# A change to a kernel

A Trainium2 kernel in Tile. Each change is traced through the code before it is run; then its result is given, and at the end why.

## The inputs

From the reference program:

~~~python
D_MODEL = 1024
BATCH = 1
SEQ = 2048
DEPTH = 1
MLSTM_HEADS = 4
MLSTM_HEAD_DIM = 128
MLSTM_WIDTH = MLSTM_HEADS * MLSTM_HEAD_DIM
MLSTM_CHUNK = 128
N_GATES = 4 * MLSTM_HEADS
MLA_HEADS = 4
QK_NOPE = 128
QK_ROPE = 64
V_HEAD = 128
Q_LORA = 256
KV_LORA = 128
MLA_WIDTH = MLA_HEADS * V_HEAD
Q_BLOCK = 128
ROPE_THETA = 10000.0
D_MIX = MLSTM_WIDTH + MLA_WIDTH
OFF_Q = 0
OFF_K = OFF_Q + MLSTM_WIDTH
OFF_V = OFF_K + MLSTM_WIDTH
OFF_O = OFF_V + MLSTM_WIDTH
OFF_G = OFF_O + MLSTM_WIDTH
OFF_CQ = OFF_G + N_GATES
OFF_CKV = OFF_CQ + Q_LORA
OFF_KR = OFF_CKV + KV_LORA
IN_COLS = OFF_KR + QK_ROPE
D_FF = 2816
CONV_WIDTH = 3
PLE_DIM = 256
EPS = 1e-6
kernel_name = 'hybrid_mlstm_mla_convffn_block'
_drawn_inputs = setup_inputs
def setup_inputs(seed: int = 0) -> dict:
    key = jax.random.key(seed)
    ks = jax.random.split(key, 24)
    f32 = jnp.float32
    def nrm(k, shape, scale):
        return jax.random.normal(k, shape, f32) * scale
    def gain(k, shape):
        return 1.0 + 0.02 * jax.random.normal(k, shape, f32)
    gate_i = nrm(ks[4], (DEPTH, 2, MLSTM_HEADS), 0.1)
    gate_f = jnp.linspace(3.0, 6.0, MLSTM_HEADS, dtype=f32) + nrm(ks[5], (DEPTH, 2, MLSTM_HEADS), 0.1)
    b_gates = jnp.stack([gate_i, gate_f], axis=2).reshape(DEPTH, N_GATES)
    return {
        'x': nrm(ks[0], (BATCH, SEQ, D_MODEL), 1.0),
        'p': nrm(ks[1], (DEPTH, BATCH, SEQ, PLE_DIM), 1.0),
        'ln_mix_g': gain(ks[2], (DEPTH, D_MODEL)),
        'w_in': nrm(ks[3], (DEPTH, D_MODEL, IN_COLS), D_MODEL ** -0.5),
        'b_gates': b_gates,
        'conv_qk_w': nrm(ks[6], (DEPTH, CONV_WIDTH, 2 * MLSTM_WIDTH), CONV_WIDTH ** -0.5),
        'conv_qk_b': nrm(ks[7], (DEPTH, 2 * MLSTM_WIDTH), 0.02),
        'mlstm_norm_g': gain(ks[8], (DEPTH, MLSTM_WIDTH)),
        'q_norm_g': gain(ks[9], (DEPTH, Q_LORA)),
        'w_uq': nrm(ks[10], (DEPTH, Q_LORA, MLA_HEADS * (QK_NOPE + QK_ROPE)), Q_LORA ** -0.5),
        'kv_norm_g': gain(ks[11], (DEPTH, KV_LORA)),
        'w_ukv': nrm(ks[12], (DEPTH, KV_LORA, MLA_HEADS * (QK_NOPE + V_HEAD)), KV_LORA ** -0.5),
        'w_out': nrm(ks[13], (DEPTH, D_MIX, D_MODEL), D_MIX ** -0.5),
        'ln_ffn_g': gain(ks[14], (DEPTH, D_MODEL)),
        'w_up': nrm(ks[15], (DEPTH, D_MODEL, 2 * D_FF), D_MODEL ** -0.5),
        'conv_ffn_w': nrm(ks[16], (DEPTH, CONV_WIDTH, 2 * D_FF), CONV_WIDTH ** -0.5),
        'conv_ffn_b': nrm(ks[17], (DEPTH, 2 * D_FF), 0.02),
        'w_down': nrm(ks[18], (DEPTH, D_FF, D_MODEL), D_FF ** -0.5),
        'ple_norm_g': gain(ks[19], (DEPTH, D_MODEL)),
        'w_ple_gate': nrm(ks[20], (DEPTH, D_MODEL, D_MODEL), D_MODEL ** -0.5),
        'w_ple_proj': nrm(ks[21], (DEPTH, PLE_DIM, D_MODEL), PLE_DIM ** -0.5),
        'ple_post_g': gain(ks[22], (DEPTH, D_MODEL)),
        'final_g': gain(ks[23], (D_MODEL,)),
    }
def setup_inputs(seed=0):
    import zlib
    import numpy as np
    out = dict(_drawn_inputs(seed))
    spreads = {}
    factors = {'ln_mix_g': 4.211,
     'conv_qk_b': 64.0,
     'mlstm_norm_g': 31.963,
     'q_norm_g': 8.0,
     'kv_norm_g': 8.0,
     'ln_ffn_g': 4.344,
     'conv_ffn_b': 4.432,
     'ple_norm_g': 64.0,
     'ple_post_g': 56.512,
     'final_g': 8.462}
    for name, (base, spread) in spreads.items():
        noise = np.random.default_rng([zlib.crc32(name.encode()), seed]).standard_normal(out[name].shape)
        drawn = base * np.exp(spread * noise) if base else spread * noise
        out[name] = __import__('jax').numpy.asarray(drawn.astype(out[name].dtype))
    for name, factor in factors.items():
        out[name] = (out[name] * factor).astype(out[name].dtype)
    return out
~~~

## The kernel

This version passes the check below. Parts that the changes do not touch are left out, as marked.

~~~python
from contextlib import ExitStack
import itertools
from itertools import chain
import concourse.bass as bass
import concourse.tile as tile
from concourse import mybir
from concourse.masks import make_identity
from concourse._compat import with_exitstack
F32 = mybir.dt.float32
F32R = mybir.dt.float32r
BF16 = mybir.dt.bfloat16
AF = mybir.ActivationFunctionType
# ... lines 13 to 16 left out
P = 128
S = 2048
D = 1024
KT = D // P
NT = S // P
NH = 4
W_IN_COLS = 2512
OFF_K = 512
OFF_V = 1024
OFF_O = 1536
OFF_R = 2048
NREST = W_IN_COLS - OFF_R
DFF = 2816
NC2 = DFF // P
# ... lines 31 to 37 stand in the diff
def pause(n):
    for _ in range(n):
        yield
def _f(ap):
    return ap.bitcast(F32)
def _rot(kind, idx):
    idx = list(idx)
# ... lines 45 to 48 left out
class Block:
    def __init__(self, ctx, tc, d):
# ... lines 51 to 54 left out
        self.cst = ctx.enter_context(tc.tile_pool(name="cst", bufs=1))
        self.sm1 = ctx.enter_context(tc.tile_pool(name="sm1", bufs=1))
# ... lines 57 to 59 left out
        self.ident = self.cst.tile([P, P], F32, name="ident")
        make_identity(nc, self.ident)
        self.nhalf = self.cst.tile([P, 8], F32, name="nhalf")
        nc.vector.memset(self.nhalf, -0.5)
        self.gt = self.cst.tile([P, 16, 16], F32, name="gt")
        self.raw, self.ops, self.p1tag = {}, {}, None
# ... lines 66 to 73 left out
        self.wo_d = dt([NH, P, D], F32, name="wo_d")
# ... lines 75 to 77 left out
        self.r_d = dt([S], F32, name="r_d")
# ... lines 79 to 88 left out
    def at(self, tag, shape, dt=F32, name=None):
        pool = {"x": self.px, "w": self.pw}.get(tag[0], self.place)
        return pool.tile(shape, dt, name=name or f"pl_{tag}", tag=tag)
    def stat(self, n, name):
        t = self.smp.tile([P, 1 if n == 1 else 8], F32, name=name, tag="c1" if n == 1 else "c8")
        return t[:, 0:n]
    def split(self, src, hi, lo, act=True, sub=None):
        nc = self.nc
        if act:
            nc.scalar.copy(hi, src)
        else:
            nc.vector.tensor_copy(hi, src)
        (sub or nc.vector).tensor_tensor(lo, src, _f(hi), op=ALU.subtract)
    def split_g(self, src, g, hi, lo):
        nc = self.nc
        nc.scalar.activation(hi, src, AF.Copy, scale=g)
        nc.vector.scalar_tensor_tensor(lo, src, g, _f(hi), op0=ALU.mult, op1=ALU.subtract)
    def mm3(self, out, lh, ll, rh, rl, first, last, more=False):
# ... lines 107 to 109 left out
        mm(out, lh, rh, start=False, stop=last)
    def rsq(self, ssq, n, inv, r=None):
        nc = self.nc
        t = self.stat(n, "rsm")
        nc.gpsimd.tensor_scalar(t, ssq, inv, EPS, op0=ALU.mult, op1=ALU.add)
        r = self.stat(n, "rsr") if r is None else r
        nc.gpsimd.tensor_tensor(r, t, self.nhalf[:, :n], op=ALU.pow)
        return r
    def row_bcast(self, tile_, ap, n):
        self.nc.sync.dma_start(tile_, ap.unsqueeze(0).broadcast_to([P, n]))
        return tile_
    def run(self, out):
# ... lines 122 to 126 left out
        pools(left, "left", ("sc", 4))
        pools(right, "right", ("tr", 2), ("pv", 1), ("ml", 1))
# ... lines 129 to 136 left out
        left.close()
    def bank(self, shape=None, name="bk"):
        return self.psc.tile(shape or [P, 512], F32, name=name, tag="sc")
    def tbank(self, shape=None, name="tb"):
        return self.ptr.tile(shape or [P, 4, P], F32, name=name, tag="tr")
    def in_proj(self):
# ... lines 143 to 148 stand in the diff
            x = xs.pop(st)
            for kt in range(KT):
                self.mm3(ps[:, :NREST], x[:, 0, kt], x[:, 1, kt], ws[kt][:, 0, :NREST], ws[kt][:, 1, :NREST],
                         kt == 0, kt == KT - 1)
            return ps
# ... lines 154 to 178 stand in the diff
                if kt % 2 == 0:
                    raws.append(self.at(f"w{8 + kt // 2}", [P, 2, 512], name="wraw"))
                xr.append(self.at(f"t{kt}", [P, 512], name="x_c"))
                if kt < 2:
                    nc.sync.dma_start(raws[0][:, kt, :NREST], w_in[0, :, kt, OFF_R:OFF_R + NREST])
                    if kt == 0:
                        nc.scalar.dma_start(gcol, d["g_turned"])
# ... lines 186 to 188 left out
            ps = [self.bank() for _ in range(4)]
            acc = self.at("u2", [P, 512], name="x_a")
            for kt in range(KT):
# ... lines 192 to 195 left out
                self.split_g(raws[kt // 2][:, kt % 2, :NREST], gcol[:, kt:kt + 1], w[:, 0, :NREST], w[:, 1, :NREST])
                self.split(xr[kt], x[:, 0], x[:, 1])
                ws.append(w)
                for n, (a, e) in enumerate(((0, 0), (1, 0), (0, 1))):
                    for st in range(4):
                        nc.tensor.matmul(ps[st][:, :NREST], x[:, a, st * P:(st + 1) * P], w[:, e, :NREST],
                                         start=kt == 0 and n == 0, stop=kt == KT - 1 and n == 2)
                if kt:
                    sq = self.at(f"u{kt % 2}", [P, 512], name="x_q")
                    nc.scalar.activation(sq, xr[kt], AF.Square)
                    tt(acc, acc, sq, op=ALU.add)
# ... lines 207 to 214 stand in the diff
            rs = self.at(f"t{st % 2}", [P, 448], name="rs")
            nc.scalar.activation(rs, ps[:, 16:NREST], AF.Copy, scale=rx)
            sc = self.at(next(srot), [P, 6, 32], name="sc6")
            nc.sync.dma_start(sc[:, 0:2], d["rope"][st * P:(st + 1) * P])
            nn = self.at(f"t{2 + st % 3}", [P, 512], name="nn")
            ssq = self.stat(2, "ssq2")
# ... lines 221 to 243 stand in the diff
        ones = self.cst.tile([P, 4], F32, name="ones")
        nc.vector.memset(ones, 1.0)
# ... lines 246 to 252 stand in the diff
        def vo_load(k):
            r = vraw[k] = self.at(f"x{(4, 5, 8, 9)[k]}", [P, 4, 512], name="vr")
            for i in range(2):
                kt = k + 4 * i
                nc.sync.dma_start(r[:, 2 * i:2 * i + 2].rearrange("p a b -> p (a b)"),
                                  d["w_in"][0, kt * P:(kt + 1) * P, OFF_V:OFF_V + 1024])
        def vo_place(n, k):
            x = self.OPX[n][k // 2]
            if x not in vplaces:
                vplaces[x] = self.at(f"x{x}", [P, 2, 2, SB], F32R, "op")
            vo[n][k] = vplaces[x][:, k % 2, 0], vplaces[x][:, k % 2, 1]
            return vo[n][k]
        def vo_sums():
            for k in range(4):
                r0, r1, r2, r3 = [vraw[k][:, i] for i in range(4)]
                g1, g2 = gcol[:, k:k + 1], gcol[:, k + 4:k + 5]
                nc.scalar.activation(r0, r0, AF.Copy, scale=g1)
                self.split(r0, *vo_place("B11", k))
                yield
                stt(r1, r1, g1, r0, op0=ALU.mult, op1=ALU.subtract)
                self.split(r1, *vo_place("T1", k))
                yield
                stt(r1, r3, g2, r1, op0=ALU.mult, op1=ALU.subtract)
                self.split(r1, *vo_place("T2", k))
                yield
                tt(r0, r1, r0, op=ALU.subtract)
                yield
        def vo_late():
# ... lines 281 to 294 stand in the diff
                yield
            for k in range(4):
                self.split_g(b22[k // 2][:, k % 2], gcol[:, k + 4:k + 5], *vo_place("B22", k))
                yield
        def load_pair(p):
            raw = []
            for e, tag in enumerate(("w12", "w13", "w0", "w1")[p % 2 * 2:p % 2 * 2 + 2]):
# ... lines 302 to 370 stand in the diff
            pass
        def prod(out, w, x, more=False):
            n = 0
            for a, lo in ((0, 0), (1, 0), (0, 1)):
                for k in range(4):
                    nc.tensor.matmul(out, w[a][:, k * P:(k + 1) * P], vo[x][k][lo], start=not more and n == 0,
                                     stop=n == 11, skip_group_check=more)
                    n += 1
        def values(st, ps):
            t = self.at(("t5", "w7")[st % 2], [P, 512], name="vo")
            nc.vector.tensor_scalar(t, ps, rcol[:, st:st + 1], None, op0=ALU.mult)
            nc.sync.dma_start(self.v_d[st], t)
        def opens(st, t):
            nc.scalar.activation(t, t, AF.Sigmoid, scale=rcol[:, st:st + 1])
            tt(t, t, go, op=ALU.mult)
            nc.sync.dma_start(self.o_d[st], t)
        def rest_y(s):
            prod(s.y, s.ops["A22"], "T4", True)
            values(2 * s.p + 1, s.y)
        def rest_z(s):
            prod(s.z, s.ops["S4"], "B22", True)
            tt(s.c12, s.c12, s.z, op=ALU.add)
            opens(2 * s.p, s.c12)
        xh, xl = [[None] * 2 for _ in range(4)], [[None] * 2 for _ in range(4)]
        qrot = _rot("w", (13, 3, 4))
        def load_qx(c, f):
            hi, lo = [self.at(f"x{4 * c + 2 * f + e}", [P, 4, 512], F32R, f"x{'hl'[e]}{c}{f}") for e in range(2)]
            xh[c][f], xl[c][f] = hi, lo
            for i in range(2):
                ks = slice(2 * i, 2 * i + 2)
                raw = self.at(next(qrot), [P, 2, 512], name="qxr")
                nc.sync.dma_start(raw, d["x_turned"][:, 4 * f + 2 * i:4 * f + 2 * i + 2, c * 512:(c + 1) * 512])
                self.split(raw, hi[:, ks], lo[:, ks])
        urot, wrot = _rot("u", (0, 1, 2)), _rot("w", (10, 11, 6, 9))
        def load_qk(j):
            raw = self.at("w12", [P, KT, P], name="wraw")
            nc.sync.dma_start(raw, d["w_in"][0, :, j * P:(j + 1) * P].rearrange("(k p) c -> p k c", p=P))
            out = []
            for f in range(2):
                w = self.at(next(wrot), [P, 4, 2, P], F32R, "wqk")
                for k in range(4):
                    kt = 4 * f + k
                    self.split_g(raw[:, kt], gcol[:, kt:kt + 1], w[:, k, 0], w[:, k, 1])
# ... lines 414 to 421 stand in the diff
            s.z = self.tbank([P, 512], name="voz")
            if p < 2:
                nc.tensor.matmul(s.y, s.ops["A11"][0][:, 0:P], vo["B11"][0][0], start=True, stop=True)
            prod(x, s.ops["A11"], "B11")
            nc.scalar.copy(s.y, x)
            if p == last:
                load_qx(0, 0)
            prod(s.z, s.ops["S1"], "T1")
            s.p5 = self.at(("t3", "t2")[p % 2], [P, SB], name="p5")
# ... lines 431 to 438 stand in the diff
            if p == last:
                load_qx(1, 1)
# ... lines 441 to 465 stand in the diff
        load_qx(2, 1)
        for _ in gates:
            pass
        self.npair = -1
        H = S // 2
        side = chain(self.absorb(), self.q_up())
# ... lines 472 to 478 stand in the diff
        def block(j, c, bank):
            ws, h = wqk[j], c // 2
            if (j, h) not in us:
                u = us[j, h] = self.at(next(urot), [P, H + 2], name="u")
                e = h * (H + 1)
                nc.vector.memset(u[:, e:e + 1], 0.0)
            ps = bank()
            for kt in range(KT):
                f, k = divmod(kt, 4)
                self.mm3(ps, ws[f][:, k, 0], ws[f][:, k, 1], xh[c][f][:, k, :], xl[c][f][:, k, :],
                         kt == 0, kt == KT - 1)
                if kt % 2 and kt < KT - 1:
# ... lines 491 to 501 left out
        def taps(j, c):
            t = self.at(next(trot), [P, 512], name="ct")
            uu, o = us[j, c // 2], (c % 2) * 512
            nc.scalar.activation(t, uu[:, o:o + 512], AF.Identity, bias=cwt[:, 3, j:j + 1], scale=cwt[:, 0, j:j + 1])
            for tap in (1, 2):
                nc.vector.scalar_tensor_tensor(t, uu[:, o + tap:o + tap + 512], cwt[:, tap, j:j + 1], t,
# ... lines 508 to 515 left out
        with self.tc.manual_schedule(engines={mybir.EngineType.PE}):
# ... lines 517 to 598 left out
    def split_kv(self, raws, quarters):
        for i in quarters:
# ... lines 601 to 608 left out
            for e in range(2):
                sl = slice((i % 2) * 1024 + e * 512, (i % 2) * 1024 + e * 512 + 512)
                self.split(raws[i % 2][:, e * 512:e * 512 + 512], hi[:, sl], lo[:, sl])
    def absorb(self):
# ... lines 613 to 616 left out
        uk, uv = [self.at(("t4", "t5")[i], [P, NH, P], name="ukvt") for i in range(2)]
        for i, t in enumerate((uk, uv)):
            nc.sync.dma_start(t, d["w_ukv_turned"][:, i])
        self.wqr = []
        for kt in range(2):
            r = self.at(("w13", "w4")[kt], [P, 768], name="wqr")
            nc.sync.dma_start(r, d["w_uq"][0, kt * P:(kt + 1) * P, :])
            self.wqr.append(r)
        def load(h):
            r = self.at("w8", [P, D], name="wor")
# ... lines 627 to 629 left out
        yield from pause(3)
        for kt in range(2):
            ps = self.gbank([P, NH, P])
            for h in range(NH):
                mm(ps[:, h], uq[:, h, kt * P:(kt + 1) * P], uk[:, h], start=True, stop=True)
            nc.scalar.copy(self.wqr[kt].rearrange("p (h c) -> p h c", h=NH)[:, :, 0:P], ps)
            yield
        for h in range(NH):
            wh, wl = [self.at(t, [P, D], F32R, "woa") for t in ("w5", "w7")]
            self.split(raw, wh, wl)
            if h + 1 < NH:
# ... lines 641 to 647 stand in the diff
                self.mm3(ps, us[:, 0], us[:, 1], wh[:, fs], wl[:, fs], True, True)
                o = self.at(("t6", "w2")[hf], [P, 512], name="woo")
                nc.scalar.copy(o, ps)
                nc.sync.dma_start(self.wo_d[h, :, fs], o)
            yield
    def q_up(self):
        nc, d = self.nc, self.d
        wq = []
        for kt in range(2):
            w = [self.at(("w3", "w5", "w7", "w2")[2 * kt + i], [P, 768], F32R, "wq") for i in range(2)]
            self.split(self.wqr[kt], w[0], w[1])
            wq.append(w)
        rw = lambda kt, i: wq[kt][i].rearrange("p (h c) -> p h c", h=NH)[:, :, P:192]
        def load(c):
            raw = self.at("t4", [P, 2, 256], name="qraw")
# ... lines 663 to 665 left out
        for _ in range(3):
            yield
        for c in range(8):
            sl = slice(c * 256, (c + 1) * 256)
            cc = self.at("w8", [P, 2, 2, 256], F32R, "cq")
            self.split(raw, cc[:, 0], cc[:, 1])
# ... lines 672 to 680 left out
            for t in range(2):
# ... lines 682 to 688 left out
                tt = self.at("t5", [P, 4, NH, 32], name="qtt")
# ... lines 690 to 698 left out
                for i in range(2):
                    h = 2 * t + i
                    ws = slice(h * 192, h * 192 + P)
# ... lines 702 to 716 left out
    def gates(self):
# ... lines 718 to 726 left out
        V = nc.vector
# ... lines 728 to 750 left out
        pt = pbank()
# ... lines 752 to 774 left out
        pt = self.pml.tile([P, 2, 16], F32, name="gps", tag="ml")
        nc.tensor.matmul(pt, sel, mg, start=True, stop=True)
        rr = self.sm1.tile([P, 2, 16], F32, name="rr")
# ... lines 778 to 784 left out
        pt = self.pml.tile([P, 16], F32, name="gps", tag="ml")
# ... lines 786 to 789 left out
        pt = pbank()
# ... lines 791 to 797 left out
        nc.scalar.activation(em, em, AF.Exp, scale=-1.0)
# ... lines 799 to 815 left out
        pt = pbank()
        nc.tensor.transpose(pt, sb, self.ident)
        V.tensor_copy(cols["s"], pt)
    def mlstm(self):
# ... lines 820 to 871 left out
        for c in range(NT):
# ... lines 873 to 878 left out
            rows = []
# ... lines 880 to 908 left out
            sc = mbank([P, NH, P])
# ... lines 910 to 914 left out
            cst = [cf, cb]
# ... lines 916 to 943 left out
            ssq = self.stat(4, "dsq")
# ... lines 945 to 957 left out
    def attend_begin(self):
# ... lines 959 to 995 left out
        def expo(s, kb):
            if kb % 2 == 0:
                s.pe = self.at(next(prot), [P, 2, 512], name="pe")
            nc.scalar.activation(s.pe[:, kb % 2], s.banks[kb], AF.Exp, bias=s.nm, scale=ASCALE,
                                 accum_out=s.rs[:, kb:kb + 1])
# ... lines 1001 to 1005 left out
        self.steps = load_q, split_q, score_bank, start, soft, expo
# ... lines 1007 to 1020 left out
    def attend(self, side):
# ... lines 1022 to 1036 left out
        def pv(w, half):
            h, pr, pts = w.h, w.pr, w.pts
            if half == 0:
                w.ps = self.ppv.tile([P, 2, 256], F32, name="ppv", tag="pv")
# ... lines 1041 to 1054 left out
        order = "s0 E1 . s1 E2 . . t0 . s2 . E3 . t1 . s3 . . X e0 t2 . . t3 V . .".split()
        ends = "E1 t0 . E2 t1 . E3 t2 . t3 V . . . . . . . . .".split()
        rate = SIDE / (len(seq) * order.count("."))
        due = [0.0]
# ... lines 1059 to 1064 left out
        def sums(half):
# ... lines 1066 to 1073 left out
        self.o, last, self.orot = o, len(seq) - 1, _rot("t", range(6))
        for i, (h, qt) in enumerate(seq):
# ... lines 1076 to 1081 left out
            if i == last - 1:
                late = self.split_ops(("T2", "B21", "T3", "T4", "B22"))
# ... lines 1084 to 1121 left out
        for _ in side:
# ... lines 1123 to 1125 left out
        for _ in late:
            pass
    def opening(self, o):
        o.load(-8)
        ops, prep = self.split_ops(("B11", "T1")), chain(self.prep_a(-8), self.prep_b(-8))
        next(ops)
        yield from pause(3)
        for n, _ in enumerate(ops):
# ... lines 1134 to 1139 left out
        for _ in prep:
# ... lines 1141 to 1159 left out
    def osums(self):
        tt = self.nc.vector.tensor_tensor
# ... lines 1162 to 1177 left out
        self.cw = []
# ... lines 1179 to 1183 left out
    def ffn_taps(self, bank):
# ... lines 1185 to 1188 left out
        for a, cw in enumerate(self.cw):
            pc = bank[:, a * P:a * P + nct]
# ... lines 1191 to 1198 left out
    NUP = 2 * NC2
# ... lines 1200 to 1202 left out
    def sums(self):
# ... lines 1204 to 1210 left out
        kt = 8 * g + k + i // 2 * self.BLOCKS[3 + g][2]
        return self.d["w_down"][0, kt * P:(kt + 1) * P, i % 2 * SB:i % 2 * SB + SB]
    def sum4(self, src, dst, k=0, gain=None):
# ... lines 1214 to 1221 left out
        tt = nc.vector.tensor_tensor
        tt(t1, b12, b11, op=ALU.subtract)
        if gain:
            stt = nc.vector.scalar_tensor_tensor
# ... lines 1226 to 1241 left out
        kt = k + i // 2 * 4
# ... lines 1243 to 1283 left out
        for _ in range(n):
# ... lines 1285 to 1287 left out
        (blk, n, k), raw, _ = self.loaded.pop(0)
# ... lines 1289 to 1319 left out
    def down_load(self, i):
        nc = self.nc
        g, pr = divmod(i - self.NUP, 8)
# ... lines 1323 to 1334 left out
    def down_out(self, i, which=(0, 1)):
        g, pr = divmod(i - self.NUP, 8)
# ... lines 1337 to 1343 left out
        self.npair = getattr(self, "npair", -1) + 1
# ... lines 1345 to 1354 left out
        for _ in chain(self.prep_a(i), self.prep_b(i)):
            pass
    def prep_a(self, i):
        nc = self.nc
        tt = nc.vector.tensor_tensor
# ... lines 1360 to 1366 left out
        ops = self.ops[i] = {}
# ... lines 1368 to 1386 left out
    def prep_b(self, i):
        nc = self.nc
        tt = nc.vector.tensor_tensor
        b = i // NC2 if 0 <= i < self.NUP else 0
        flat = lambda t: t.rearrange("p k c -> p (k c)")
        raw, ops = self.raw.pop(i), self.ops[i]
        sg = raw[3] if b else flat(raw[0])
        if not b:
            sv, n = flat(raw[1]), sg.shape[1]
            lo, hi = slice(0, n // 2), slice(n // 2, n)
            tt(sg[:, lo], sv[:, hi], sg[:, lo], op=ALU.subtract)
            tt(sg[:, hi], sg[:, hi], sg[:, lo], op=ALU.subtract)
            yield
        ops["S2"], ops["S4"] = self.up_pair(sg)
        if 0 <= i < NC2:
            nc.sync.dma_start(self.s_d[i, 1], sg)
        yield
    def stream(self, out):
        nc = self.nc
        tt = nc.vector.tensor_tensor
        add = lambda o, a, b: tt(o, a, b, op=ALU.add)
# ... lines 1408 to 1411 left out
        class Pair:
            pass
        def prod(out, w, x, more=False, cols=slice(0, SB)):
            wh, wl = w
            ops = self.xop[x]
            first, last = not more, len(ops) - 1
            for a, lo in ((wh, 0), (wl, 0), (wh, 1)):
                for k, parts in enumerate(ops):
                    nc.tensor.matmul(out, a[:, k * P:(k + 1) * P], parts[lo][:, cols], start=first,
                                     stop=lo == 1 and k == last, skip_group_check=more)
                    first = False
        def rest_y(s):
            prod(s.y, s.ops["A22"], "T4", True)
            if s.acc:
                add(s.o[1][:, L], s.o[1][:, L], s.y)
                if s.out:
                    first.done(s, 1)
                    return
                nc.sync.dma_start(self.h2_d[2 * s.pr + 1], s.o[1])
                if s.i >= gate.first - 8:
                    gate.factor(s.o[1], 2 * s.pr + 1)
            elif s.gate:
                gate.part(s, 1, 0, s.y)
            else:
                nc.scalar.copy(s.uv[:, 2:2 + SB], s.y)
        def rest_z(s):
            prod(s.z, s.ops["S4"], "B22", True)
            if s.acc:
                add(s.o[0][:, H], s.o[0][:, H], s.z)
                if s.out:
                    first.done(s, 0)
                    return
                nc.sync.dma_start(self.h2_d[2 * s.pr], s.o[0])
                if s.i >= gate.first - 8:
                    gate.factor(s.o[0], 2 * s.pr)
            elif s.gate:
                add(s.c12, s.c12, s.z)
                gate.part(s, 0, 1, s.c12)
            else:
                add(s.ug[:, 2 + SB:2 + 2 * SB], s.ug[:, 2 + SB:2 + 2 * SB], s.z)
# ... lines 1452 to 1489 left out
        prev, n = None, blocks[-1][0] + blocks[-1][1]
        sums, wsums = self.sums(), chain(*[self.wsums(g) for g in range(3)])
        steps = {**{c: sums for c in (6, 9, 12, 15)}, **{NC2 + c: wsums for c in range(4, 15)}}
# ... lines 1493 to 1497 left out
        for i in range(blocks[0][0], n):
# ... lines 1499 to 1504 left out
            def side(at):
                bank = prev.spare if at % 2 and prev else s.spare
# ... lines 1507 to 1601 left out
            prev = s
        ET = mybir.EngineType
        with self.tc.manual_schedule(engines={ET.PE, ET.DVE, ET.Activation}):
# ... lines 1605 to 1620 left out
class Out:
    def __init__(self, b):
        self.b, self.nc, self.d = b, b.nc, b.d
        self.rot, self.tiles, self.next, self.norm = _rot("", ("w11", "u2", "u0", "u1", "w7")), None, [], {}
        self.parts = {}
    def tile(self, i, e):
        return i + 8 + 4 * e if i < -4 else 2 * i + 16 + e
    def load(self, i):
        b = self.b
        raw, self.rb = [], []
        for e in range(2):
            c = self.tile(i, e)
            raw.append(b.at(("w12", "w13", "w0", "w1")[i % 2 * 2 + e], [P, KT, P], name="yr"))
            self.nc.sync.dma_start(raw[e], b.y_d[c])
            self.rb.append(b.row_bcast(b.at(f"t{6 + e}", [P, SB], name="rb"), b.ri_d[c].rearrange("h t -> (h t)"), SB))
        b.raw[i] = raw
    def scale(self, i, e):
        a = self.b.raw[i][e][:, 4:8].rearrange("p h t -> p (h t)")
        self.nc.vector.tensor_tensor(a, a, self.rb[e], op=ALU.mult)
    def load_x(self, i, e):
        c = self.tile(i, e)
        t = self.b.at(next(self.rot), [P, D], name="xt")
        self.nc.sync.dma_start(t, self.d["x"][0, c * P:(c + 1) * P, :])
        if e == 0:
            self.next = [t]
            self.tiles = self.tiles or self.next
        else:
            self.tiles.append(t)
    def done(self, s, e):
        b, nc, t = self.b, self.nc, s.o[e]
        nc.sync.dma_start(b.h1_d[self.tile(s.i, e)], t)
        ssq = b.stat(2, "nt_s")
        for f in range(2):
            nc.scalar.activation(b.at("s2", [P, SB], BF16, "junk"), t[:, f * SB:f * SB + SB], AF.Square,
                                 accum_out=ssq[:, f:f + 1])
        s1 = b.stat(1, "nt_t")
        nc.gpsimd.tensor_tensor(s1, ssq[:, 0:1], ssq[:, 1:2], op=ALU.add)
# ... lines 1658 to 1664 stand in the diff
        xo = b.at(f"t{4 + f if i > -5 else 2 * e + f}", [P, 4, P], name="nt_o")
        pt = bank.rearrange("p (k t) -> p k t", t=P)
        for j in range(4):
            kt = f * 4 + j
            nc.tensor.transpose(pt[:, j], t[:, kt * P:(kt + 1) * P], b.ident)
        if i > -5:
            nc.scalar.copy(xo, pt)
        else:
            for j in range(4):
                nc.scalar.activation(xo[:, j], pt[:, j], AF.Copy, scale=b.g2[0][:, f * 4 + j:f * 4 + j + 1])
            self.parts[f, e] = xo
        nc.sync.dma_start(b.x2_d[:, f * 4:f * 4 + 4, c * P:(c + 1) * P], xo)
    def sum(self, i, n):
        b, p = self.b, self.parts
        o, x, y = ((p[0, 1], p[0, 1], p[0, 0]), (p[1, 1], p[1, 1], p[0, 1]), (p[0, 0], p[1, 1], p[0, 0]),
                   (p[1, 0], p[1, 0], p[1, 1]))[n]
        self.nc.vector.tensor_tensor(o, x, y, op=ALU.subtract)
        self.nc.sync.dma_start(b.t_d[0, n, :, :, (i + 8) * P:(i + 9) * P], o)
    def beside(self, s, at, bank):
# ... lines 1684 to 1693 stand in the diff
            for n in ((0,), (1,), (2, 3))[at - 4]:
                self.sum(i - 2, n)
        if (i, at) == (-8, 1):
            self.load(-7)
        if i < 0 and at == 5:
            self.load_x(i, 1)
            (self.load if i < -2 else b.up_load)(i + 2)
        if i < -1 and at == 6:
            self.load_x(i + 1, 0)
        if i < 0 and at == 7:
            self.tiles = self.next
        if (i, at) == (-7, 7):
            b.load_taps()
        if (i, at) == (-5, 6):
            b.ffn_taps(bank)
class Gate:
    def __init__(self, b, out):
# ... lines 1711 to 1713 left out
        self.late = self.whole = None
        self.hrot, self.pjrot = _rot("", ("u0", "w1", "u1", "u2")), _rot("", ("w11", "t6", "t7"))
# ... lines 1716 to 1719 left out
    def prep_p(self, st):
        b = self.b
        pt = b.at(f"s{st % 2}", [P, 2, P], name="p_t")
        self.nc.sync.dma_start(pt, self.d["p_turned"][:, :, st * P:(st + 1) * P])
        ph = b.at(f"t{4 + st % 2}", [P, 2, 2, P], F32R, "ph")
        b.split(pt, ph[:, 0], ph[:, 1])
        return ph
    def load_weights(self):
        raw = self.raw = self.b.at("x3", [P, 2, D], name="pwr")
# ... lines 1729 to 1747 left out
        nc.scalar.activation(o, ps, AF.Square, accum_out=self.ssq[:, f:f + 1])
# ... lines 1749 to 1760 left out
    def factor(self, h, st):
        b = self.b
        ssq = b.stat(1, "nt_s")
        self.nc.scalar.activation(b.at("t6", [P, D], BF16, "junk"), h, AF.Square, accum_out=ssq)
        b.rsq(ssq, 1, 1.0 / D, self.rn[:, st:st + 1])
    def turn(self, i, e, f, ps):
        b, nc = self.b, self.nc
        if f == 0:
            self.raws.setdefault(i, []).append(b.at(f"w{12 + e}", [P, KT, P], name="gwr"))
        pt, h = ps.rearrange("p (k t) -> p k t", t=P), self.ha[2 * (i - self.first) + e]
        for j in range(4):
            kt = f * 4 + j
            nc.tensor.transpose(pt[:, j], h[:, kt * P:(kt + 1) * P], b.ident)
        nc.scalar.copy(self.raws[i][e][:, f * 4:f * 4 + 4], pt)
        if e and f:
            b.raw[i] = self.raws.pop(i)
    def load_pj(self):
        for st, f in itertools.islice(self.quarters, 1):
# ... lines 1779 to 1785 left out
    def part(self, s, e, f, c, final=True):
        b, nc = self.b, self.nc
        st = 2 * s.pr + e
# ... lines 1789 to 1791 left out
        nc.scalar.activation(g, c, AF.Sigmoid, scale=self.rn[:, st:st + 1])
# ... lines 1793 to 1800 left out
        self.late = s, e, f, h
# ... lines 1802 to 1821 left out
        st = 2 * s.pr + e
# ... lines 1823 to 1826 left out
    def last(self, s, cols, ps):
        b, nc = self.b, self.nc
        st, h, pj, c = NT - 1, s.h[1], self.pj[0][2], cols.start // (SB // 2)
# ... lines 1830 to 1844 left out
    def square_half(self, s, c):
        b, nc = self.b, self.nc
        cols = slice(c * SB // 2, (c + 1) * SB // 2)
        nc.scalar.activation(b.at("s2", [P, SB], BF16, "junk")[:, cols], s.h[1][:, cols], AF.Square, scale=1.0 / 32.0,
                             accum_out=s.ends[:, c:c + 1])
# ... lines 1850 to 1858 left out
        st, h = NT - 1, s.h[1]
# ... lines 1860 to 1920 left out
def kernel(**inputs):
# ... lines 1922 to 1929 left out
    turned = lambda a: _np.ascontiguousarray(a.T.reshape(-1, P, S).transpose(1, 0, 2))
# ... lines 1931 to 1946 left out
~~~

## The check

Each version is built for the chip and then run in the instruction-level simulator with its race detector on. The run must end, and the outputs must be finite and agree with the reference within bounds. A version can fail by a data race, a semaphore race, a deadlock, NaN or inf, wrong values, a read of memory that it has not written, or a refusal by the build. The simulator fills memory that was never written with NaN and refuses most reads of bytes that still belong to an earlier tile. Tile gives a tile its slot at its first write; tiles of one tag take their slots in the order in which the code first writes them, while other ready work may be reordered; a deadlock over slots is found when the kernel is built.

## Change 1, to the kernel above

~~~diff
--- before.py
+++ after.py
@@ -31,7 +31,7 @@
 PLE = 256
 EPS = 1e-6
 SB = 512
-LAG_T, LAG_R = 1, 2
+LAG_T = 1
 SIDE = 668
 KSCALE = 128.0 ** -0.5
 ASCALE = 192.0 ** -0.5
@@ -143,6 +143,7 @@
         nc, d = self.nc, self.d
         tt, stt = nc.vector.tensor_tensor, nc.vector.scalar_tensor_tensor
         rrot, trot, srot = _rot("w", (8, 9, 11)), _rot("t", (0, 1, 3, 2)), _rot("s", range(3))
+        urot = chain((f"{u}" for _ in range(5) for u in ("u0", "u1", "t7")), ("u0", "u1"))
         w_in = d["w_in"][0].rearrange("(a b p) c -> a p b c", b=2, p=P)
         def nat(st):
             ps = self.tbank([P, 512]) if st < 6 else self.bank()
@@ -154,25 +155,16 @@
         def load_x(st):
             t = xq[st] = self.at(next(rrot), [P, KT, P], name="x_t")
             nc.sync.dma_start(t, d["x_turned"][:, :, st * P:(st + 1) * P])
-        def inv_rms(st, parts):
-            n = len(parts)
-            ps = self.pml.tile([P, n, 4], F32, name="ssp", tag="ml")
-            for i, ops in enumerate(parts):
-                for k, p in enumerate(ops):
-                    nc.tensor.matmul(ps[:, i], p, ones, start=k == 0, stop=k == len(ops) - 1)
-            t = self.stat(n, "rsm")
-            nc.vector.tensor_scalar(t, ps[:, :, 0], 1.0 / D, EPS, op0=ALU.mult, op1=ALU.add)
-            nc.gpsimd.tensor_tensor(rcol[:, st:st + n], t, self.nhalf[:, :n], op=ALU.pow)
-        def ssq_x(st, x_t):
-            sq = self.at("u2" if st % 2 or st > 13 else "w10", [P, KT, P], name="x_sq")
-            nc.scalar.activation(sq, x_t, AF.Square)
-            ss = self.at("t7", [P, 4, P], name="x_ss")
-            tt(ss, sq[:, 0:4], sq[:, 4:8], op=ALU.add)
-            tt(ss[:, 0:2], ss[:, 0:2], ss[:, 2:4], op=ALU.add)
-            inv_rms(st, [(ss[:, 0], ss[:, 1])])
-        def split_x(st, x_t):
+        def load_rows(st):
+            t = rows[st] = self.at("u2" if st % 2 else "w10", [P, D], name="x_n")
+            nc.sync.dma_start(t, d["x"][0, st * P:(st + 1) * P, :])
+        def square(st):
+            t, ss = rows.pop(st), self.stat(1, "x_ss")
+            nc.scalar.activation(t, t, AF.Square, accum_out=ss)
+            self.rsq(ss, 1, 1.0 / D, rcol[:, st:st + 1])
+        def split_x(st):
             x = xs[st] = self.at(f"x{(12, 13, 14, 15, 12, 13, 14, 15, 10, 11, 14, 15)[st - 4]}", [P, 2, KT, P], F32R, "xs")
-            self.split(x_t, x[:, 0], x[:, 1])
+            self.split(xq.pop(st), x[:, 0], x[:, 1])
         def first_block():
             raws, xr = [], []
             for kt in range(KT):
@@ -207,8 +199,8 @@
                 else:
                     nc.scalar.activation(acc, xr[0], AF.Square)
             return ps, acc
-        def rest(st, ps):
-            rx = rcol[:, st:st + 1]
+        def rest(st):
+            ps, rx = done.pop(st), rcol[:, st:st + 1]
             for i, o in ((0, st), (8, NT - 1 - st)):
                 nc.vector.scalar_tensor_tensor(self.gt[:, i:i + 8, o], ps[:, i:i + 8], rx, bg[:, i:i + 8],
                                                op0=ALU.mult, op1=ALU.add)
@@ -221,23 +213,29 @@
             nc.scalar.activation(nn[:, 0:256], rs[:, 0:256], AF.Square, scale=1.0 / 16.0, accum_out=ssq[:, 0:1])
             nc.scalar.activation(nn[:, 256:384], rs[:, 256:384], AF.Square, accum_out=ssq[:, 1:2])
             nc.gpsimd.tensor_scalar(ssq[:, 1:2], ssq[:, 1:2], 1.0 / 128, None, op0=ALU.mult)
-            r = self.rsq(ssq, 2, 1.0)
-            nc.vector.scalar_tensor_tensor(nn[:, 0:256], rs[:, 0:256], r[:, 0:1], gn[:, 0:256], op0=ALU.mult, op1=ALU.mult)
-            nc.vector.scalar_tensor_tensor(nn[:, 256:384], rs[:, 256:384], r[:, 1:2], gn[:, 256:384], op0=ALU.mult, op1=ALU.mult)
+            part.append((st, rs, sc, nn, self.rsq(ssq, 2, 1.0)))
+        def normed():
+            st, rs, sc, nn, r = part.pop(0)
+            x12 = rs[:, 384:448].rearrange("p (a c) -> p a c", a=2)
+            for a in range(2):
+                tt(sc[:, 2 + 2 * a:4 + 2 * a], x12, sc[:, a:a + 1].broadcast_to([P, 2, 32]), op=ALU.mult)
+            tt(nn[:, 384:416], sc[:, 2], sc[:, 5], op=ALU.subtract)
+            tt(nn[:, 416:448], sc[:, 3], sc[:, 4], op=ALU.add)
+            nc.vector.tensor_copy(nn[:, 448:512], nn[:, 384:448])
+            stt(nn[:, 0:256], rs[:, 0:256], r[:, 0:1], gn[:, 0:256], op0=ALU.mult, op1=ALU.mult)
+            stt(nn[:, 256:384], rs[:, 256:384], r[:, 1:2], gn[:, 256:384], op0=ALU.mult, op1=ALU.mult)
             nc.sync.dma_start(self.vv_d[:, st], nn[:, 256:384])
-            turn, x12 = nc.gpsimd.tensor_tensor, rs[:, 384:448].rearrange("p (a c) -> p a c", a=2)
-            for a in range(2):
-                turn(sc[:, 2 + 2 * a:4 + 2 * a], x12, sc[:, a:a + 1].broadcast_to([P, 2, 32]), op=ALU.mult)
-            turn(nn[:, 384:416], sc[:, 2], sc[:, 5], op=ALU.subtract)
-            turn(nn[:, 416:448], sc[:, 3], sc[:, 4], op=ALU.add)
-            nc.gpsimd.tensor_copy(nn[:, 448:512], nn[:, 384:448])
-            return nn
-        def turn_rest(st, nn):
+            full.append((st, nn))
+        def turn_rest():
+            st, nn = full.pop(0)
             pt = self.ppv.tile([P, 4, P], F32, name="rtp", tag="pv")
             for j in range(4):
                 nc.tensor.transpose(pt[:, j, :], nn[:, j * P:(j + 1) * P], self.ident)
-            rt = self.at(f"u{st % 2}", [P, 4, P], name="rt")
-            nc.scalar.copy(rt, pt)
+            turned.append((st, pt))
+        def take_turned(act=False):
+            st, pt = turned.pop(0)
+            rt = self.at(next(urot), [P, 4, P], name="rt")
+            (nc.scalar.copy if act else nc.vector.tensor_copy)(rt, pt)
             nc.sync.dma_start(self.rest_d[:, :, st * P:(st + 1) * P], rt)
         gcol = self.cst.tile([P, KT], F32, name="gcol")
         rcol = self.cst.tile([P, NT], F32, name="rcol")
@@ -246,7 +244,7 @@
         warm = self.stat(1, "warm")
         nc.scalar.activation(warm, self.nhalf[:, 0:1], AF.Copy, scale=2.0)
         wp = self.pml.tile([P, P], F32, name="warm", tag="ml")
-        nq, xq, xs, done, ws = {}, {}, {}, {}, []
+        xq, xs, rows, done, ws, part, full, turned = {}, {}, {}, {}, [], [], [], []
         ET = mybir.EngineType
         vo = {n: [None] * 4 for n in self.OPX}
         vraw, vplaces = {}, {}
@@ -281,14 +279,15 @@
             for k in range(4):
                 self.split_g(vraw[k][:, 2], gcol[:, k + 4:k + 5], *vo_place("B21", k))
                 yield
+            for k in range(4):
+                self.split(vraw[k][:, 0], *vo_place("T3", k))
+                yield
             t4 = [self.at(f"w{12 + i}", [P, 2, SB], name="vt4") for i in range(2)]
             b22 = [self.at(("w11", "u2")[i], [P, 2, SB], name="vb22") for i in range(2)]
             for k in range(4):
-                r, t = vraw[k], t4[k // 2][:, k % 2]
                 kt = k + 4
                 nc.sync.dma_start(b22[k // 2][:, k % 2], d["w_in"][0, kt * P:(kt + 1) * P, OFF_O:OFF_O + 512])
-                self.split(r[:, 0], *vo_place("T3", k))
-                stt(t, r[:, 2], gcol[:, kt:kt + 1], r[:, 1], op0=ALU.mult, op1=ALU.subtract)
+                stt(t4[k // 2][:, k % 2], vraw[k][:, 2], gcol[:, kt:kt + 1], vraw[k][:, 1], op0=ALU.mult, op1=ALU.subtract)
                 yield
             for k in range(4):
                 self.split(t4[k // 2][:, k % 2], *vo_place("T4", k))
@@ -302,69 +301,72 @@
                 raw.append(self.at(tag, [P, KT, P], name="xr"))
                 nc.sync.dma_start(raw[e], d["x_turned"][:, :, (2 * p + e) * P:(2 * p + e + 1) * P])
             self.raw[VO + p] = raw
-        def finish(st):
-            if 0 <= st < NT:
-                nq[st] = rest(st, done.pop(st))
-            if 0 <= st - LAG_R < NT:
-                turn_rest(st - LAG_R, nq.pop(st - LAG_R))
-        with self.tc.manual_schedule(engines={ET.PE, ET.DVE, ET.Activation}):
+        def some(steps, n):
+            for _ in range(n):
+                next(steps)
+        order = {ET.PE, ET.DVE, ET.Activation}
+        VO, self.npair = 1000, 2
+        sums, late = vo_sums(), vo_late()
+        take = {4: (0,), 5: (1, 2), 6: (3,), 7: (4, 5), 8: (6,), 9: (7, 8), **{st: (st - 1,) for st in range(10, NT)}}
+        with self.tc.manual_schedule(engines=order):
             for _ in range(8):
                 nc.tensor.matmul(wp, self.ident, self.ident, start=True, stop=True)
             ps, acc = first_block()
-        done.update(enumerate(ps))
-        for st in (4, 5):
-            load_x(st)
-        gn = self.at("t5", [P, 384], name="gn")
-        self.row_bcast(gn[:, 0:256], d["q_norm_g"][0], 256)
-        self.row_bcast(gn[:, 256:384], d["kv_norm_g"][0], 128)
-        bg = self.row_bcast(self.cst.tile([P, 16], F32, name="bg"), d["b_gates"][0], 16)
-        for st in (4, 5):
-            split_x(st, xq[st])
-        with self.tc.manual_schedule(engines={ET.PE}):
-            done[4] = nat(4)
-            inv_rms(0, [(acc[:, st * P:(st + 1) * P],) for st in range(4)])
-        VO, self.npair = 1000, 2
-        sums, late = vo_sums(), vo_late()
-        prep = None
-        for st in range(4, NT):
-            if st + 2 < NT:
-                load_x(st + 2)
-            if st in (5, 7, 9, 11):
-                vo_load(st // 2 - 2)
-            if st == 12:
-                load_pair(0)
-            if st > 4:
+            done.update(enumerate(ps))
+            load_x(4)
+            load_x(5)
+            load_rows(4)
+            gn = self.at("t5", [P, 384], name="gn")
+            self.row_bcast(gn[:, 0:256], d["q_norm_g"][0], 256)
+            self.row_bcast(gn[:, 256:384], d["kv_norm_g"][0], 128)
+            bg = self.row_bcast(self.cst.tile([P, 16], F32, name="bg"), d["b_gates"][0], 16)
+            load_x(6)
+            split_x(4)
+            split_x(5)
+            ps = self.pml.tile([P, 4, 4], F32, name="ssp", tag="ml")
+            for st in range(4):
+                nc.tensor.matmul(ps[:, st], acc[:, st * P:(st + 1) * P], ones, start=True, stop=True)
+            t = self.stat(4, "rsm")
+            nc.vector.tensor_scalar(t, ps[:, :, 0], 1.0 / D, EPS, op0=ALU.mult, op1=ALU.add)
+            nc.gpsimd.tensor_tensor(rcol[:, 0:4], t, self.nhalf[:, :4], op=ALU.pow)
+            load_rows(5)
+            for st in range(4, NT):
+                if turned:
+                    take_turned()
+                if len(full) > 1:
+                    turn_rest()
                 done[st] = nat(st)
-            ssq_x(st, xq.pop(st))
-            if st + 2 < NT:
-                split_x(st + 2, xq[st + 2])
-            for i in ((0, 1), (2,), (3,), (4,), (5,))[st - 4] if st < 9 else (st - 3,):
-                finish(i)
-            for _ in range(2 * (st > 6)):
-                next(sums, None)
-            if st == 14:
-                prep = chain(self.prep_a(VO), self.prep_b(VO))
-            if st > 13:
-                for _ in range(2):
-                    next(late)
-                    next(prep)
-        for _ in chain(sums, prep):
-            pass
-        pr = self.pml.tile([NT, P], F32, name="rrp", tag="ml")
-        nc.tensor.transpose(pr, rcol, self.ident)
-        rr = self.at(next(srot), [NT, P], name="rr")
-        nc.vector.tensor_copy(rr, pr)
-        nc.sync.dma_start(self.r_d.rearrange("(t p) -> t p", p=P), rr)
-        for st in range(NT - 3, NT + 2):
-            finish(st)
-        load_pair(1)
-        cw = self.at(next(srot), [32, P], name="cw")
-        nc.sync.dma_start(cw[0:24], d["conv_qk_w"][0].rearrange("t (j p) -> (t j) p", p=P))
-        nc.sync.dma_start(cw[24:32], d["conv_qk_b"][0].rearrange("(j p) -> j p", p=P))
-        pc = self.tbank([P, 32])
-        nc.tensor.transpose(pc, cw, self.ident[:32, :32])
-        cwt = self.cst.tile([P, 4, 8], F32, name="cwt")
-        nc.vector.tensor_copy(cwt.rearrange("p a b -> p (a b)"), pc)
+                if st + 2 < NT:
+                    split_x(st + 2)
+                if st + 3 < NT:
+                    load_x(st + 3)
+                if turned:
+                    take_turned()
+                for _ in range(len(part)):
+                    normed()
+                for i in take[st]:
+                    rest(i)
+                square(st)
+                if st + 2 < NT:
+                    load_rows(st + 2)
+                if st in (4, 6, 8, 10):
+                    vo_load(st // 2 - 2)
+                some(sums, {6: 1, 7: 1, 9: 1, 15: 1}.get(st, 2 if st > 7 else 0))
+                if 10 < st < 15:
+                    some(late, 1)
+                if st == 11:
+                    load_pair(0)
+                if st == 14:
+                    prep = chain(self.prep_a(VO), self.prep_b(VO))
+                    some(prep, 1)
+                if st == 15:
+                    some(prep, 3)
+                if full:
+                    turn_rest()
+            load_pair(1)
+            cw = self.at(next(srot), [32, P], name="cw")
+            nc.sync.dma_start(cw[0:24], d["conv_qk_w"][0].rearrange("t (j p) -> (t j) p", p=P))
+            nc.sync.dma_start(cw[24:32], d["conv_qk_b"][0].rearrange("(j p) -> j p", p=P))
         go = self.row_bcast(self.at("t6", [P, 512], name="go"), d["mlstm_norm_g"][0], 512)
         gates = self.gates()
         class Pair:
@@ -414,8 +416,58 @@
                 out.append(w)
             return out
         us, wqk = {}, {}
-        prev, last = None, NT // 2 - 1
-        for p in range(NT // 2):
+        last = NT // 2 - 1
+        with self.tc.manual_schedule(engines=order):
+            s = Pair()
+            s.p, s.ops = 0, self.ops[VO]
+            x, s.y = [self.bank(name=f"vo{n}") for n in "xy"]
+            s.z = self.tbank([P, 512], name="voz")
+            nc.tensor.matmul(s.y, s.ops["A11"][0][:, 0:P], vo["B11"][0][0], start=True, stop=True)
+            prod(x, s.ops["A11"], "B11")
+            some(prep, 2)
+            self.ops.pop(VO)
+            take_turned(True)
+            rest(15)
+            normed()
+            turn_rest()
+            nc.scalar.copy(s.y, x)
+            some(late, 1)
+            take_turned(True)
+            prod(s.z, s.ops["S1"], "T1")
+            normed()
+            turn_rest()
+            some(late, 1)
+            pr = self.pml.tile([NT, P], F32, name="rrp", tag="ml")
+            nc.tensor.transpose(pr, rcol, self.ident)
+            s.p5 = self.at("t3", [P, SB], name="p5")
+            nc.scalar.copy(s.p5, s.z)
+            take_turned(True)
+            rr = self.at(next(srot), [NT, P], name="rr")
+            nc.vector.tensor_copy(rr, pr)
+            nc.sync.dma_start(self.r_d.rearrange("(t p) -> t p", p=P), rr)
+            prod(s.y, s.ops["S2"], "T2", True)
+            some(late, 2)
+            s.c12 = self.at("t0", [P, SB], name="c12")
+            nc.scalar.copy(s.c12, s.y)
+            prod(x, s.ops["A12"], "B21", True)
+            pc = self.ppv.tile([P, 32], F32, name="rtp", tag="pv")
+            nc.tensor.transpose(pc, cw, self.ident[:32, :32])
+            prep = chain(self.prep_a(VO + 1), self.prep_b(VO + 1))
+            some(prep, 1)
+            values(0, x)
+            cwt = self.cst.tile([P, 4, 8], F32, name="cwt")
+            nc.vector.tensor_copy(cwt.rearrange("p a b -> p (a b)"), pc)
+            some(prep, 3)
+            prod(s.y, s.ops["S3"], "T3", True)
+            some(late, 2)
+            tt(s.p5, s.p5, s.y, op=ALU.add)
+            some(late, 4)
+            opens(1, s.p5)
+            some(late, 2)
+            some(prep, 2)
+            load_pair(2)
+        prev = s
+        for p in range(1, NT // 2):
             s = Pair()
             s.p, s.ops = p, self.ops.pop(VO + p)
             x, s.y = [self.bank(name=f"vo{n}") for n in "xy"]
@@ -431,8 +483,10 @@
             nc.scalar.copy(s.p5, s.z)
             if p == last:
                 load_qx(0, 1)
-            if prev:
-                rest_y(prev)
+            rest_y(prev)
+            if p == 1:
+                for _ in late:
+                    pass
             prod(s.y, s.ops["S2"], "T2", True)
             s.c12 = self.at(("t0", "t1")[p % 2], [P, SB], name="c12")
             nc.scalar.copy(s.c12, s.y)
@@ -441,25 +495,17 @@
                 wqk[0] = load_qk(0)
             else:
                 self.up_prep(VO + p + 1)
-            if 0 < p < last - 1:
+            if p < last - 1:
                 load_pair(p + 2)
-            if p == 0:
-                for _ in range(4):
-                    next(late)
             prod(x, s.ops["A12"], "B21", True)
             values(2 * p, x)
-            if prev:
-                rest_z(prev)
+            rest_z(prev)
             if p == last:
                 load_qx(3, 0)
-            if p == 0:
-                for _ in late:
-                    pass
-                load_pair(2)
             prod(s.y, s.ops["S3"], "T3", True)
             tt(s.p5, s.p5, s.y, op=ALU.add)
             opens(2 * p + 1, s.p5)
-            for _ in range(4 * (p > 0)):
+            for _ in range(4):
                 next(gates, None)
             prev = s
         load_qx(3, 1)
@@ -472,7 +518,7 @@
         rrow = [self.row_bcast(self.at(f"w{i}", [P, H], name="rrow"), self.r_d[i * H:(i + 1) * H], H) for i in range(2)]
         due, made = [-11.0], set()
         def pump():
-            due[0] += 1.12
+            due[0] += 1.16
             while due[0] >= 1:
                 next(side, None)
                 due[0] -= 1
@@ -641,7 +687,7 @@
                 raw = load(h + 1)
             us = self.at(f"s{h % 2}", [P, 2, P], F32R, "uvs")
             self.split(uv[:, h], us[:, 0], us[:, 1])
-            yield from pause(3 if h else 2)
+            yield from pause(4 if h else 2)
             for hf in range(2):
                 fs = slice(hf * 512, hf * 512 + 512)
                 ps = self.gbank()
@@ -1658,7 +1704,7 @@
         self.norm[s.i, e] = t, b.rsq(s1, 1, 1.0 / D)
     def scaled(self, i, e):
         t, r = self.norm[i, e]
-        self.nc.scalar.activation(t, t, AF.Copy, scale=r)
+        self.nc.gpsimd.tensor_scalar(t, t, r, None, op0=ALU.mult)
     def turn(self, i, e, f, bank):
         b, nc = self.b, self.nc
         t, c = self.norm[i, e][0], self.tile(i, e)
@@ -1684,10 +1730,8 @@
         b, i = self.b, s.i
         if i > 1:
             return
-        if at == 7 and -8 <= i - 1 < 0:
-            self.scaled(i - 1, 1)
-        if at == 1 and -8 <= i - 2 < 0:
-            self.scaled(i - 2, 0)
+        if at in (5, 7) and -8 <= i - 1 < 0:
+            self.scaled(i - 1, int(at == 5))
         if 0 < at < 5 and -8 <= i - 2 < 0:
             self.turn(i - 2, *((1, 0), (1, 1), (0, 0), (0, 1))[at - 1], bank)
         if -8 <= i - 2 < -4 and 3 < at < 7:
~~~

### Trace

1. The hunks in order.
 - `LAG_R` is dropped.
 - `urot` is added, 17 names over tags u0, u1, t7.
 - `inv_rms` and `ssq_x` go. `load_rows` and `square` (tags u2, w10; `rcol`) come.
 - `rest` and `turn_rest` are cut into `rest`, `normed`, `turn_rest` and `take_turned`, joined by the lists `part`, `full` and `turned`. The rope arithmetic moves from GpSimd to VectorE.
 - `vo_late` does all T3 splits before the T4 subtractions.
 - The main loop over `st` is rewritten with manual order on three engines.
 - The pair p=0 is written out by hand, and the loop starts at p=1.
 - Pump rate 1.16 and `pause(4)`.
 - `scaled` moves to GpSimd and is called at `at` 5 and 7.

2. Generator counts: does any bare `next` run out? `vo_sums` yields 16 times. `some(sums, …)` takes 1, 1, 2, 1 for st 6..9, then 2 each for 10..14, then 1, which totals 16. `vo_late` yields 20 times. It takes 4 in st 11..14, then 1+1+2+2+4+2=12 in p=0, and the `for _ in late` at p=1 takes the last 4. B21 is complete before `prod(x, s.ops["A12"], "B21", True)`, T3 before its product, T4 (16 steps) before `rest_y(prev)`, and B22 before `rest_z(prev)`. These counts close.

3. Are the raw tiles there when summed? `vo_load` runs at st 4, 6, 8, 10, and the first uses are at st 6 (k=0), 9 (k=1), 11 (k=2) and 13 (k=3). Each load is written earlier. The T4 subtraction reads `vraw[k][:, 1]` and `[:, 2]`, which nothing overwrites after `vo_sums` finishes. The table `OPX` is left out, so which T3 place sits on which tag is not decided here.

4. PSUM "sc" has four slots. The first block fills four. `nat(4)` and `nat(5)` use "tr". `nat(6)` needs bank 0, read by `rest(0)` at st 4. `nat(7)` and `nat(8)` need banks read at st 5, and `nat(9)` one read at st 6. `nat(10)` follows `rest(6)` at st 8, and `nat(15)` follows `rest(11)` at st 12. The p=0 banks x and y follow `rest(12)` and `rest(13)`. Every reader precedes its successor, so no slot cycle appears there.

5. The nn tile uses tag `t{2 + st % 3}`. `rest(6)` at st 8 wants t2 while nn of 3 is still unturned, because `turn_rest` for 3 stands at the end of st 8. Can this hang? ScalarE waits, but PE's transposes need only nn 3 (finished by `normed` at st 7) and the "pv" slot, emptied by `take_turned` at the head of st 8. None of these depends on ScalarE's later work. `rest(8)` against nn 5 at st 9 has the same form, and there the slot is emptied by the second `take_turned`, which precedes `rest`. No cycle shows.

6. Does every row block reach `rest_d`? The only writer is `take_turned`, fed by `turn_rest`. Notation: full after `normed`, then which block is turned at the end.
 - st 4: `rest(0)`; part=[0].
 - st 5: full=[0]; part=[1,2]; turns 0.
 - st 6: full=[1,2]; part=[3]; turns 1.
 - st 7: full=[2,3]; part=[4,5]; turns 2.
 - st 8: full=[3,4,5]; part=[6]; turns 3, leaving [4,5].
 - st 9: `len(full) > 1`, so it turns 4; full=[5,6]; part=[7,8]; turns 5.
 - st 10: full=[6,7,8]; part=[9]; turns 6, leaving [7,8].
 - st 11: turns 7 first; full=[8,9]; part=[10]; turns 8.
 - st 12, 13, 14: turn 9, 10, 11, each leaving one entry.
 - st 15: full=[12,13]; part=[14]; turns 12, leaving full=[13] and turned=[12].

 That is 13 turns, blocks 0..12.

7. The p=0 block continues. `take_turned(True)` writes 12. `rest(15)` makes part=[14,15]. `normed()` gives full=[13,14], and `turn_rest()` turns 13. `take_turned(True)` writes 13. `normed()` gives full=[14,15], and `turn_rest()` turns 14. The third `take_turned(True)` writes 14. Only two `turn_rest()` calls stand in this block, so full=[15] remains.

8. Could a later line turn block 15? The rest of p=0 after the third take uses "pv" only for `pc` from `cw`. The loop from p=1 contains no `turn_rest` or `take_turned`, and the old `finish` is removed. An unprinted, unchanged line cannot call it the new way, since the earlier signature was `turn_rest(st, nn)`. `urot` has 17 names and only 15 are used, so nothing enforces the count. Columns 1920 to 2047 of `rest_d` are never written: `self.rest_d[:, :, st * P:(st + 1) * P]` is never run with st=15.

9. Who reads those columns? Before the change, `for st in range(NT - 3, NT + 2)` with `LAG_R` = 2 turned block 15, so all 16 were produced. `q_up` runs `for c in range(8)` over slices of 256 tokens, and c=7 covers 1792..2047. Its load lines are left out, but the normed query latent goes to DRAM only through `rest_d` (`vv_d` takes columns 256:384 only). The attention over the last 128 tokens must therefore fetch it there. The scratch is DRAM filled with NaN, and no dependency can supply data that no instruction writes.

10. Remaining places. `load_rows` at u2/w10 is read by `square` in the trip of its index, after its load. `scaled` is GpSimd on an SBUF tile with an SBUF [P,1] scalar; PSUM is not involved, which matters because the Trainium skill's page on PSUM says GpSimd cannot touch it. `scaled(i-1, 1)` at 5 and `(i-1, 0)` at 7 both precede the `turn` calls of the next pair. `cwt` reads `pc` after its transpose. No second fault is found.

11. Forecast: the missing sixteenth turn is certain on every schedule. The first symptom should be a read of never-written bytes of `rest_d`, which the NaN fill would also expose as NaN downstream. The build itself has no reason shown to refuse it.

Verdict before the run: it reads memory that it has not written, or goes out of bounds (chance of passing: 4 in 100).

### Result

The version produced NaN or inf.

~~~text
NonfiniteError: rest_d_86 has 32768 nan elements, 50%
~~~

## Trying a fix

Steps 6 to 9 found this fault. In `rest_d_86`, 32768 NaN likely means block 15's 128 × 2 × 128 elements, 50% of a [128, 2, 256] read at c=7 in `q_up`. One more turn is needed; the guard `len(full) > 1` withholds it.

~~~diff
--- before.py
+++ after.py
@@ -334,5 +334,5 @@
                 if turned:
                     take_turned()
-                if len(full) > 1:
+                if full:
                     turn_rest()
                 done[st] = nat(st)
~~~

With `if full:` heads turn 2, 5 and 8 at st 7, 9 and 11; ends turn 13 by st 15. The three takes in p=0 then write 13, 14 and 15, emptying every list. The later `urot` rotation still advances three times there, and the `pv` slot is emptied before each turn. The earlier turns read blocks normed one trip before, so no slot cycle appears. Left-out lines may hide a second fault. Chance of passing: 88 in 100.

The patched version passed the check.

The run confirms that sixteen blocks now reach `rest_d`, in the simulator only; no chip run was made. The patch cures the fault and keeps the change. The reader in `q_up` stays a guess at left-out lines. "The earlier turns read blocks normed one trip before" is false of blocks 3, 4, 6, 7 and 9 to 13: each moves to the end of the trip that norms it.

## Why change 1 failed

The rule comes from the code: a block reaches `self.rest_d` only when `turn_rest()` and then `take_turned()` run for it, so calls must match blocks. Before the change, `finish` ran for `st` up to `NT + 1` and called `turn_rest` for `st - LAG_R`, which covered every block. On a chip (not run) no instruction would supply those columns, so the load would fetch whatever lay in DRAM.

The trace in hindsight. Steps 6 to 8 decided it. Step 11 put a never-written read first and named NaN as its other face; the check reported the NaN. Step 8 is false in saying that 15 of the 17 `urot` names are used: in the failing version the loop's 12 takes draw from the chain, and the 3 takes of p=0 draw from the `_rot("u", (0, 1, 2))` that `urot` is bound to before that block. Its conclusion, that nothing enforces the count, stands. Step 9 rested on the left-out load lines of `q_up`. The failing version was built and ran, which bears out steps 4 and 5 on slots. The patched version turns block 3 at st 7, before `rest(6)`, so its pass does not test the wait of step 5. It takes 13 names from the chain and keeps 3 takes in p=0.

To carry over. When a pipelined loop is recast as lists with the tail unrolled by hand, run the lists to the end and check that every block is popped from each and that its store is issued.
